# A change to a kernel

A Trainium2 kernel in raw Bass. Each change is traced through the code before it is run; then its result is given, and at the end why.

## The inputs

From the reference program:

~~~python
D_MODEL = 1024
BATCH = 1
SEQ = 1024
DEPTH = 2
GRID_W = 64
CTX_LEN = 256
HEAD_DIM = 64
ROPE_THETA = 10000.0
EPS = 1e-6
Q_BLOCK = 128
NEG_INF = -1e30
ATTN_SCALE = HEAD_DIM ** -0.5
A_HEADS = 8
A_KV_HEADS = 2
B_HEADS = 8
B_KV_HEADS = 2
B_WINDOW = 128
C_WIDTH = 512
C_CONV = 31
D_HEADS = 8
NA_KH = 8
NA_KW = 16
A_Q = A_HEADS * HEAD_DIM
A_KV = A_KV_HEADS * HEAD_DIM
B_Q = B_HEADS * HEAD_DIM
B_KV = B_KV_HEADS * HEAD_DIM
D_W = D_HEADS * HEAD_DIM
EVEN_WIDTHS = (A_Q, A_KV, A_KV, A_Q, B_Q, B_KV, B_KV, B_Q)
ODD_WIDTHS = (C_WIDTH, C_WIDTH, C_WIDTH, D_W, D_W, D_W, D_W)
EVEN_IN = sum(EVEN_WIDTHS)
ODD_IN = sum(ODD_WIDTHS)
EVEN_MIX = A_Q + B_Q
ODD_MIX = C_WIDTH + D_W
DEPTH_2 = 1
CHUNK = 64
N_MIXERS = 4
GLA_HEADS = 4
GLA_DK = (D_MODEL // 2) // GLA_HEADS
GLA_DV = D_MODEL // GLA_HEADS
GLA_GATE_RANK = 16
GLA_TAU = 16.0
GLA_IN = 2 * GLA_HEADS * GLA_DK + 2 * GLA_HEADS * GLA_DV + GLA_GATE_RANK
POOL_WINDOWS = (2, 4, 8, 16)
POOL_GROUPS = len(POOL_WINDOWS)
def setup_inputs(seed=0):
    out = dict(first_inputs(seed))
    for name, value in second_inputs(seed + 1).items():
        if name != "x":
            out[name + "_2"] = value
    return out
def setup_inputs(seed=0):
    import zlib
    import numpy as np
    out = dict(_drawn_inputs(seed))
    spreads = {}
    factors = {'mod_b': 3.976,
     'norm_g': 5.072,
     'a_q_gain': 8.0,
     'a_k_gain': 8.0,
     'b_sink': 8.0,
     'c_dw_b': 8.0,
     'c_ln_g': 7.54,
     'c_ln_b': 8.0,
     'd_rpb': 8.0,
     'ffn_norm_w_2': 4.266,
     'final_norm_w_2': 2.838,
     'gla_norm_w_2': 4.95,
     'ffn_conv_b_2': 4.321}
    for name, (base, spread) in spreads.items():
        noise = np.random.default_rng([zlib.crc32(name.encode()), seed]).standard_normal(out[name].shape)
        drawn = base * np.exp(spread * noise) if base else spread * noise
        out[name] = __import__('jax').numpy.asarray(drawn.astype(out[name].dtype))
    for name, factor in factors.items():
        out[name] = (out[name] * factor).astype(out[name].dtype)
    return out
~~~

## The kernel

This version passes the check below. Parts that the changes do not touch are left out, as marked.

~~~python
from contextlib import ExitStack
import concourse.bass as bass
from concourse import mybir
from concourse.alu_op_type import AluOpType as ALU
ACT = mybir.ActivationFunctionType
F32 = mybir.dt.float32
AX_X = mybir.AxisListType.X
P = 128
LAT, CTX, D = 1024, 256, 1024
TOK = LAT + CTX
KT = D // P
BANK = 512
SLOT = 3 * BANK
# ... lines 14 to 17 left out
GH, GDV, CHUNK, NCH = 4, 256, 64, LAT // 64
# ... lines 19 to 74 left out
def group_plan(sizes):
    items = [(g, j) for g, n in enumerate(sizes) for j in range(n)]
    first = [sum(sizes[:g]) for g in range(len(sizes) + 1)]
    steps = [dict() for _ in range(len(items) + 24)]
    at = -1
    for n, (g, j) in enumerate(items):
        steps[n]["F"] = n
        at = max(at + 1, first[g + 1] + 3)
        steps[at]["B"] = n
        steps[at + 2]["PV"] = n
        if j == 0:
            steps[first[g + 1]]["M0"] = g
            steps[first[g + 1] + 1]["M1"] = g
            steps[first[g + 1] + 1]["R0"] = g
            steps[first[g + 1] + 2]["R1"] = g
            steps[at]["NB"] = g
        if j == sizes[g] - 1:
            steps[at + 3]["OE"] = g
            steps[at + 5]["DEN"] = g
            steps[at + 7]["RC"] = g
            steps[at + 7]["MIX"] = g
            steps[at + 8]["OM"] = g
    while not steps[-1]:
        steps.pop()
    return items, first, steps
def program(nc, wall, wdown, wglr, wgate2, vec, xl_in, xc_in, consts, ropes, bmask, dmask, rpb, out):
    with ExitStack() as ctx:
# ... lines 102 to 116 left out
        DEC = sb("chunk_decay", [P, GH, NCH])
# ... lines 118 to 122 left out
        ps = ctx.enter_context(nc.psum_tensor("ps", [P, 8 * BANK], F32))
# ... lines 124 to 153 left out
        GKT = area(16384, 4, LAT)
# ... lines 155 to 159 left out
        STATE = area(40960, 2, GDV)
# ... lines 161 to 165 left out
        R_PS, KV_PS, O_PS, SSQ_PS = 0, 2 * BANK, 4 * BANK, 6 * BANK
        BLK, NBLK = 4, GH * NCH // 4
# ... lines 168 to 176 left out
        S1, S24, S3 = [v.rearrange("p (k m) -> p k m", k=4) for v in (XC[:, 1024:1536], XC[:, 1536:2048], area(40960, BANK))]
# ... lines 178 to 189 left out
        UP_FIRST = [0, 6 * BANK]
# ... lines 191 to 231 left out
        g_ready = sem("act_tiles_ready")
# ... lines 233 to 251 left out
        kv_ready = sem("chunk_kv_ready")
        st_ready = sem("state_ready")
# ... lines 254 to 317 left out
        S_T, NM_BC, PV_O, MISC = 0, 4 * BANK, 6 * BANK, 7 * BANK
# ... lines 319 to 357 left out
        D_TB = [4 * BANK, 5 * BANK]
# ... lines 359 to 374 left out
        TB, OB = 6 * BANK, 7 * BANK
        MROW = area(14336, MOD0 * P)[0:2, :]
        def mod_rows(m, n=1):
            q, r = divmod(m, 4)
            b = (TB if q == 3 else tile("mod0", "mod")[1] + q * BANK) + r * P
# ... lines 380 to 577 left out
        def _(pe):
# ... lines 579 to 690 left out
            def grid_attention(t_next):
                for s in range(2):
                    pe.wait_ge(ps_free[s], (t_next + 1 - s) // 2)
                def scores(u):
# ... lines 695 to 698 left out
                    for c, n in D_CHUNKS:
                        k0 = LAT if c == D_LOCAL else b0 + c
                        for a in range(2):
                            r = slice(64 * a, 64 * a + 64)
                            o = S_T + 2 * a * BANK + c
# ... lines 704 to 758 left out
            def soft_attention(at, t_next):
# ... lines 760 to 773 left out
                def fill(n):
# ... lines 775 to 779 left out
                    for half in range(2):
                        r = slice(64 * half, 64 * half + 64)
                        o = S_T + (2 * (n % 2) + half) * BANK
                        mm = pe.matmul(ps[:, o:o + BANK], QK[r, 4, kt * P:(kt + 1) * P], QK[r, 0:4, c0:c1],
# ... lines 784 to 786 left out
                for st, ahead in zip(at["plan"], at["plan"][1:] + [{}]):
# ... lines 788 to 801 left out
                    if "PV" in st:
# ... lines 803 to 809 left out
                        for kv in range(2):
                            for half in range(2):
                                r = slice(64 * half, 64 * half + 64)
                                o = PV_O + 256 * kv
                                heads = p[:, kv * BANK:(kv + 1) * BANK].rearrange("p (x a q) -> p x a q", x=2, a=2)[:, :, half, :]
                                mm = pe.matmul(ps[r, o:o + 256], VE[:, kt, 64 * kv:64 * kv + 64], heads,
                                               start=(j == 0 and kv == 0), stop=(j == len(groups[g]["keys"]) - 1),
# ... lines 817 to 861 left out
                    mm = pe.matmul(ps[:, o:o + 512], H[:, k, i * P:(i + 1) * P], W[:, :, k, :],
                                   start=(k == 0), stop=(k == KT - 1))
                mm.then_inc(ps_ready, 1)
            def layer_norm_sums():
                t, o = tile("od", "lnm")
                wait_slot(t)
                for j in range(4):
                    pe.wait_ge(conv_done, j + 1)
                    for c, n in lat:
                        mm = pe.matmul(ps[:, o + c:o + c + n], ONES, U[:, j, PAD + c:PAD + c + n], start=(j == 0), stop=(j == 3))
                mm.then_inc(ps_ready, 1)
            def layer_norm_squares():
                t, o = tile("od", "lnv")
                wait_slot(t)
                for j in range(4):
                    pe.wait_ge(sq_ready, SQ_BASE["ln"] + j + 1)
                    for c, n in lat:
                        mm = pe.matmul(ps[:, o + c:o + c + n], ONES, XC[:, c:c + n], start=(j == 0), stop=(j == 3))
                    if j < 3:
                        mm.then_inc(sq_used, 1)
                mm.then_inc(ps_ready, 1)
            for x, kind in enumerate(("cg", "dq", "dk", "dg")):
                for j in range(4):
                    if (kind, j) == ("dk", 0):
                        layer_norm_sums()
                    if (kind, j) == ("dk", 2):
                        layer_norm_squares()
                    product(("od", kind, j), g0 + 12 + 4 * x + j, hrow, full if kind == "dk" else lat)
            pe.wait_ge(g_ready, G_BASE["od_end"])
            grid_attention(TINDEX[("odO", "res", 0)])
            pe.wait_ge(d_mixed, QT)
            pe.wait_ge(mix_ready, 4)
            for m in range(KT):
                product(("odO", "res", m), GBASE["odO"] + m,
                        lambda k, c, n: CG[:, k, c:c + n] if k < 4 else DG[:, k - 4, c:c + n], lat)
            norm_sums("n2")
            def hg(k, c, n):
                return HG[:, k, c:c + n]
            g0 = GBASE["gla"]
            for m in range(4):
                product(("gla", "k", m), g0 + m, hg, lat, (lambda k: (h_ready, 16 + k + 1)) if m == 0 else None)
            pe.wait_ge(small_in, 32)
            t, o = tile("gla", "glr")
            wait_slot(t)
            for k in range(KT):
                for c, n in lat:
                    mm = pe.matmul(ps[0:16, o + c:o + c + n], GSMALL_Wv[:, k, :], HG[:, k, c:c + n], start=(k == 0), stop=(k == KT - 1))
            mm.then_inc(ps_ready, 1)
            pe.wait_ge(glr_ready, 1)
            for m in range(4):
                t, o = tile("gla", "z", m)
                wait_slot(t)
                for c, n in lat:
                    mm = pe.matmul(ps[:, o + c:o + c + n], GSMALL_2[:, m * P:(m + 1) * P], GLR[0:16, c:c + n], start=True, stop=True)
                mm.then_inc(ps_ready, 1)
                if m % 2 == 0:
                    for i in range(4):
                        wait_weight(g0 + 4 + 2 * m + i)
                for n in range(4 * m, 4 * m + 4):
                    i = n % QT
                    t, o = tile("gla", "v", n)
                    wait_slot(t)
                    for k in range(KT):
                        mm = pe.matmul(ps[:, o:o + 512], HG[:, k, i * P:(i + 1) * P], W[:, :, k, :],
                                       start=(k == 0), stop=(k == KT - 1))
                    mm.then_inc(ps_ready, 1)
            for h in range(GH):
                product(("gla", "q", h), g0 + 12 + h, hg, lat)
                pe.wait_ge(kd_ready, h + 1)
                if h:
                    pe.wait_ge(kt_free, h)
                for i in range(QT):
                    mm = pe.transpose(ps[:, TB + i * P:TB + (i + 1) * P], GKT[:, h, i * P:(i + 1) * P], IDENT)
                mm.then_inc(kt_ready, 1)
            tn = TINDEX[("glaO", "res", 0)]
            for s in range(2):
                pe.wait_ge(ps_free[s], (tn + 1 - s) // 2)
            pe.wait_ge(kt_free, GH)
            pe.wait_ge(g_ready, G_BASE["gla_end"])
            steps = GH * NCH
            def kv(i):
# ... lines 943 to 949 stand in the diff
                h, c = divmod(i, NCH)
                blk = i // BLK
                pe.wait_ge(st_ready, i + 1)
                if i % BLK == 0 and blk >= 2:
                    pe.wait_ge(oe_ready, blk - 1)
                for half in range(2):
                    col = O_PS + (blk % 2) * BANK + half * 256 + (c % BLK) * CHUNK
                    mm = pe.matmul(ps[:, col:col + CHUNK], STATE[:, i % 2, half * P:(half + 1) * P],
                                   GQT[:, h, c * CHUNK:(c + 1) * CHUNK], start=True, stop=True)
                mm.then_inc(o_ready, 1)
            def r_product(i):
                m, k = divmod(i, KT)
                if k == 0:
                    wait_weight(g0 + 16 + m)
                    if m:
                        pe.wait_ge(r_free, m)
                for c, n in lat:
                    mm = pe.matmul(ps[:, R_PS + c:R_PS + c + n], W[:, (g0 + 16 + m) % WSLOTS, k, :], HG[:, k, c:c + n],
                                   start=(k == 0), stop=(k == KT - 1))
                if k == KT - 1:
                    mm.then_inc(r_ready, 1)
            def head_sums(h):
                if h:
                    pe.wait_ge(gn_ms, h)
                pe.wait_ge(gn_sum, h + 1)
                for c, n in lat:
# ... lines 976 to 987 stand in the diff
            g1 = GBASE["glaO"]
            def gla_out(m, k):
                t, o = tile("glaO", "res", m)
                for c, n in lat:
                    mm = pe.matmul(ps[:, o + c:o + c + n], W[:, (g1 + m) % WSLOTS, k, :], GR[:, k, c:c + n],
                                   start=(k == 0), stop=(k == KT - 1))
                if k == KT - 1:
                    mm.then_inc(ps_ready, 1)
            wait_weight(g1)
            for k in range(6):
                pe.wait_ge(gm_ready, k + 1)
                gla_out(0, k)
            pe.wait_ge(oe_ready, NBLK)
            head_sums(3)
            wait_weight(g1 + 1)
            for k in range(6):
                gla_out(1, k)
            for m in range(2):
                for k in range(6, KT):
                    pe.wait_ge(gm_ready, k + 1)
                    gla_out(m, k)
            for m in range(2, KT):
                product(("glaO", "res", m), g1 + m, lambda k, c, n: GR[:, k, c:c + n], lat)
            norm_sums("n4")
            g0 = GBASE["up"]
            pe.wait_ge(ps_free[0], TINDEX[("glaO", "res", KT - 1)] // 2 + 1)
            for m in range(2):
                wait_weight(g0 + m)
                for k in range(KT):
                    if m == 0:
                        pe.wait_ge(h_ready, 24 + k + 1)
                    for c, n in lat:
                        o = UP_FIRST[m] + c
                        mm = pe.matmul(ps[:, o:o + n], W[:, ring_of(g0 + m) % WSLOTS, k, :], HG[:, k, c:c + n],
                                       start=(k == 0), stop=(k == KT - 1))
                mm.then_inc(up_ready, 1)
            def block_product(bank, weights, tokens, start):
                for k in range(4):
                    mm = pe.matmul(ps[:, bank * BANK:(bank + 1) * BANK], weights[:, k, :], tokens[:, k, :],
                                   start=(start and k == 0), stop=(k == 3), skip_group_check=True)
                return mm
            h11, h21, h22 = HG[:, 0:4, 0:512], HG[:, 4:8, 0:512], HG[:, 4:8, 512:1024]
            def last_part(j):
                pe.wait_ge(c2_read, 2 * j + 1)
                pe.wait_ge(w_sums, 4 * j + 4)
                block_product(up_banks(j)[2], S24, h22, False).then_inc(u_c12, 1)
            for j in range(UP_T // 2 - 1):
                g = g0 + 2 * (j + 1)
                for x in range(2):
                    wait_weight(g + x)
                a1, a2 = [W[:, ring_of(g + x) % WSLOTS] for x in range(2)]
                b = up_banks(j)
                if j == 0:
                    pe.wait_ge(ps_free[1], TINDEX[("n4", "nrm", 0)] // 2 + 1)
                elif j == 1:
                    pe.wait_ge(fc_ready, 2)
                else:
                    pe.wait_ge(c11_read, j - 1)
                block_product(b[1], a1[:, 4:8, :], h21, True)
                if j:
                    last_part(j - 1)
                if j >= 2:
                    pe.wait_ge(c2_read, 2 * (j - 2) + 2)
                block_product(b[0], a1[:, 0:4, :], h11, True).then_inc(u_c11, 1)
                if j == 0:
                    pe.wait_ge(fc_ready, 2)
                    pe.wait_ge(h_sums, 4)
                block_product(b[3], a2[:, 4:8, :], T4, True)
                pe.wait_ge(u_copied, 3 * j + 1)
                pe.wait_ge(w_sums, 4 * j + 3)
                block_product(b[0], S24, T2, False).then_inc(u_u2, 1)
                if j >= 2:
                    pe.wait_ge(c12_read, j - 1)
                block_product(b[2], S1, T1, True)
                pe.wait_ge(u_copied, 3 * j + 2)
                block_product(b[0], S3, T3, False).then_inc(u_u3, 1)
            last_part(UP_T // 2 - 2)
            for m in range(KT):
                t, o = tile("down", "res", m)
                wd = WD_FIRST if m == 0 else WD[m % 2]
# ... lines 1068 to 1081 left out
        def _(act):
# ... lines 1083 to 1147 left out
            def grid_attention():
# ... lines 1149 to 1155 left out
                def copy(u, c):
# ... lines 1157 to 1161 left out
                    act.activation(DPT[:, u % 2, c * BANK:c * BANK + n], ps[:, D_TB[tg % 2]:D_TB[tg % 2] + n], ACT.Copy)\
# ... lines 1163 to 1172 left out
            def soft_attention(at):
                ring, items = at["ring"], at["items"]
                for st in at["plan"]:
                    if "F" in st:
# ... lines 1177 to 1184 left out
                        o = S_T + 2 * (n % 2) * BANK
                        act.activation(ring[n % len(ring)], ps[:, o:o + 2 * BANK], ACT.Copy).then_inc(at["filled"], 1)
# ... lines 1187 to 1245 left out
            for m in range(4):
                evac(("gla", "k", m), GKT[:, m, :], LAT)
# ... lines 1248 to 1265 left out
            for h in range(GH):
                evac(("gla", "q", h), GQT[:, h, :], LAT, ACT.Copy, 128 ** -0.5)
                act.wait_ge(kt_ready, h + 1)
                act.activation(GKT[:, h, :], ps[:, TB:TB + LAT], ACT.Copy).then_inc(kt_free, 1)
# ... lines 1270 to 1278 left out
            for blk in range(NBLK):
                h, q = divmod(blk, 4)
                act.wait_ge(o_ready, BLK * (blk + 1))
                act.activation(gla_o(h)[:, :, q * 256:(q + 1) * 256],
                               ps[:, O_PS + (blk % 2) * BANK:O_PS + (blk % 2 + 1) * BANK].rearrange("p (a s) -> p a s", a=2), ACT.Copy)\
# ... lines 1284 to 1308 left out
            for j in range(UP_T // 2 - 1):
                i = j + 1
                b0 = up_banks(j)[0] * BANK
# ... lines 1312 to 1314 left out
                act.activation(C_FIRST[j % 2][:, 0:512], ps[:, b0:b0 + BANK], ACT.Copy).then_inc(u_copied, 1)
                gate_silu(2 * i - 2, 2 * i if j else 1)
                act.wait_ge(u_u2, j + 1)
                act.activation(C_FIRST[j % 2][:, 512:1024], ps[:, b0:b0 + BANK], ACT.Copy).then_inc(u_copied, 1)
# ... lines 1319 to 1321 left out
                act.activation(C_SECOND[:, 0:512], ps[:, b0:b0 + BANK], ACT.Copy).then_inc(u_copied, 1)
# ... lines 1323 to 1330 left out
        def _(dve):
# ... lines 1332 to 1503 left out
            def grid_attention():
                dve.wait_ge(x_saved, 16 * (KT // 2))
                def copy(u, c):
# ... lines 1507 to 1511 left out
                    dve.tensor_copy(DPT[:, u % 2, c * BANK:c * BANK + n], ps[:, D_TB[tg % 2]:D_TB[tg % 2] + n])\
                       .then_inc(d_t_free[tg % 2], 1)
                def bias_and_maximum(u, a):
                    g, h = u // 4, 2 * (u % 4) + a
                    o = S_T + 2 * a * BANK
# ... lines 1517 to 1532 left out
                for s in range(PAIRS + 5):
                    if s >= 7 and s % 4 == 3:
                        g = s // 4 - 1
                        dve.wait_ge(d_pv, 4 * g + 4)
                        dve.tensor_tensor(gated(g), ps[:, PV_O:PV_O + BANK].rearrange("p (m q) -> p m q", m=4), gated(g), ALU.mult)\
# ... lines 1538 to 1540 left out
                        dve.tensor_tensor(gated(g), ps[:, MISC:MISC + BANK].rearrange("p (m q) -> p m q", m=4), gated(g), ALU.mult)\
# ... lines 1542 to 1555 left out
            def soft_attention(at):
# ... lines 1557 to 1566 left out
                def maximum(n):
# ... lines 1568 to 1570 left out
                    o = S_T + 2 * (n % 2) * BANK
# ... lines 1572 to 1581 left out
                    dve.tensor_tensor(top, ps[:, o:o + 2 * BANK], one, ALU.max).then_inc(at["maxed"], 1)
                for st in at["plan"]:
                    if "OE" in st:
# ... lines 1585 to 1587 left out
                        dve.tensor_tensor(gv, ps[:, PV_O:PV_O + BANK].rearrange("p (m q) -> p m q", m=4), gv, ALU.mult)\
# ... lines 1589 to 1600 left out
                    for half in range(2):
# ... lines 1602 to 1606 left out
                        dve.tensor_reduce(nm[:, 4 * half:4 * half + 4],
                                          ps[:, MISC:MISC + BANK].rearrange("p (h k) -> p h k", h=4), AX_X, ALU.max,
# ... lines 1609 to 1616 left out
                    if "OM" in st:
# ... lines 1618 to 1621 left out
                        dve.tensor_tensor(gv, ps[:, MISC:MISC + BANK].rearrange("p (m q) -> p m q", m=4), gv, ALU.mult)\
                           .then_inc(at["mixed"], 1)
                    if "F" in st and at["is_masked"][st["F"]]:
                        n = st["F"]
                        g, j = items[n]
                        o = S_T + 2 * (n % 2) * BANK
                        s = ps[:, o:o + 2 * BANK].rearrange("p (h q) -> p h q", h=HEADS)
# ... lines 1629 to 1671 left out
            dve.wait_ge(late_mod_read, 4)
            residual("evO", 0, "n1")
            dve.wait_ge(late_mod_read, 4 + KT)
            finish_mod(1, 24, MODRAW[:, :, :])
            norm("n1")
            dve.wait_ge(u_zero, 2)
            for j in range(4):
                t, o = ready("od", "cv", j)
                dve.wait_ge(sig_ready, j + 1)
                dve.tensor_tensor(U[:, j, PAD:PAD + LAT], ps[:, o:o + LAT], SG, ALU.mult).then_inc(ps_free[t % 2], 1)
                dve.wait_ge(ps_free[t % 2], t // 2 + 1)
                dve.engine_nop().then_inc(u_done, 1)
            for j in range(4):
                acc = XC[:, (j % 2) * LAT:(j % 2 + 1) * LAT]
                if j >= 2:
                    dve.wait_ge(conv_done, j - 1)
                w = VOFF["conv_w"] + CONV * j
                link(dve.tensor_scalar(acc, U[:, j, 0:LAT], V[:, w:w + 1], vcol("conv_b", j), ALU.mult, ALU.add))
                for k in range(1, CONV):
                    link(dve.scalar_tensor_tensor(acc, U[:, j, k:k + LAT], V[:, w + k:w + k + 1], acc, ALU.mult, ALU.add))
                dve.tensor_copy(U[:, j, PAD:PAD + LAT], acc).then_inc(conv_done, 1)
            t, o = ready("od", "lnm")
            for j in range(4):
                dve.scalar_tensor_tensor(U[:, j, PAD:PAD + LAT], ps[:, o:o + LAT], -1.0 / 512, U[:, j, PAD:PAD + LAT],
                                         ALU.mult, ALU.add).then_inc(ln_sub, 1)
            dve.wait_ge(ln_sub, 4)
            dve.engine_nop().then_inc(ps_free[t % 2], 1)
            t, o = ready("od", "lnv")
            mean_square("ln", 0, o, t, XC[:, LAT:2 * LAT], LAT, 512)
            for j in range(4):
                dve.tensor_tensor(U[:, j, PAD:PAD + LAT], U[:, j, PAD:PAD + LAT], XC[:, LAT:2 * LAT], ALU.mult).then_inc(ln_mul, 1)
            for j in range(4):
                dve.wait_ge(ln_act, j + 1)
                dve.wait_ge(g_ready, G_BASE["cg"] + j + 1)
                dve.tensor_tensor(CG[:, j, :], CG[:, j, :], U[:, j, PAD:PAD + LAT], ALU.mult).then_inc(mix_ready, 1)
            dve.wait_ge(mix_ready, 4)
            dve.wait_ge(g_ready, G_BASE["od_end"])
            link(dve.memset(ZERO, 0.0))
            grid_attention()
            residual("odO", 1, "n2")
            two_norms()
            dve.wait_ge(pool_done, 2)
            for m in range(4):
                t, o = ready("gla", "z", m)
                if m:
                    dve.wait_ge(kd_ready, m)
                link(dve.tensor_scalar(S01[:, 0, :], ps[:, o:o + LAT], vcol("gate_b", m), None, ALU.add))
                dve.engine_nop().then_inc(ps_free[t % 2], 1)
                dve.engine_nop().then_inc(zb_ready, 1)
                dve.wait_ge(sp_ready, m + 1)
                link(dve.scalar_tensor_tensor(S01[:, 1, :], S01[:, 0, :], 0.0, S01[:, 1, :], ALU.min, ALU.subtract))
                link(dve.tensor_tensor_scan(S01[:, 0, :], SMASK, S01[:, 1, :], 0.0, ALU.mult, ALU.add))
                gs = S01[:, 0, :].rearrange("p (c s) -> p c s", s=CHUNK)
                dve.tensor_tensor(S01[:, 1, :].rearrange("p (c s) -> p c s", s=CHUNK),
                                  gs[:, :, CHUNK - 1:CHUNK].to_broadcast([P, NCH, CHUNK]), gs, ALU.subtract).then_inc(gc_ready, 1)
                dve.wait_ge(ge_ready, m + 1)
                dve.wait_ge(g_ready, G_BASE["od_end"] + m + 1)
                dve.tensor_tensor(GKT[:, m, :], GKT[:, m, :], S01[:, 1, :], ALU.mult).then_inc(kd_ready, 1)
            def head_add(h):
                dve.wait_ge(gn_sq, 2 * h + 2)
                dve.tensor_tensor(S01[:, 0, :], S01[:, 0, :], SQ_B, ALU.add).then_inc(gn_sum, 1)
            def head_mean(h):
                dve.wait_ge(gn_ps, h + 1)
                if h:
                    dve.wait_ge(gm_ready, 2 * h)
                dve.tensor_scalar(S01[:, 1, :], ps[:, SSQ_PS:SSQ_PS + LAT], 1.0 / GDV, EPS, ALU.mult, ALU.add).then_inc(gn_ms, 1)
            def head_reciprocal(h, quarter):
                dve.wait_ge(gn_sd, h + 1)
                rs = S01[:, 1, quarter * 256:(quarter + 1) * 256]
                dve.reciprocal(rs, rs).then_inc(gn_rs, 1)
            def head_mix(h, j):
                dve.wait_ge(gn_rs, 4 * h + 4)
                x = gla_o(h)[:, j, :]
                link(dve.scalar_tensor_tensor(x, x, vcol("gla_g", 2 * h + j), S01[:, 1, :], ALU.mult, ALU.mult))
                dve.wait_ge(r_free, 2 * h + j + 1)
                dve.tensor_tensor(GR[:, 2 * h + j, :], GR[:, 2 * h + j, :], x, ALU.mult).then_inc(gm_ready, 1)
            for i in range(GH * NCH):
                h, c = divmod(i, NCH)
                dve.wait_ge(kv_ready, i + 1)
                if i >= 2:
                    dve.wait_ge(o_ready, i - 1)
                if i:
                    dve.wait_ge(st_ready, i)
                kv = ps[:, KV_PS + (i % 2) * BANK:KV_PS + (i % 2) * BANK + GDV]
                if c == 0:
                    dve.tensor_copy(STATE[:, i % 2, :], kv).then_inc(st_ready, 1)
# ... lines 1758 to 1771 stand in the diff
            head_mean(3)
            for quarter in range(4):
                head_reciprocal(3, quarter)
            for j in range(2):
                head_mix(3, j)
            residual("glaO", None, "n4")
            norm("n4", "ffn_g", lambda k: HG[:, k, :])
            dve.wait_ge(x_saved, 16 * KT)
            h11, h12, h21, h22 = HG[:, 0:4, 0:512], HG[:, 0:4, 512:1024], HG[:, 4:8, 0:512], HG[:, 4:8, 512:1024]
            dve.tensor_tensor(T1, h12, h11, ALU.subtract).then_inc(h_sums, 1)
            dve.wait_ge(h_sums, 1)
            dve.tensor_tensor(T2, h22, T1, ALU.subtract).then_inc(h_sums, 1)
            dve.wait_ge(h_sums, 2)
            dve.tensor_tensor(T4, T2, h21, ALU.subtract).then_inc(h_sums, 1)
            dve.tensor_tensor(T3, h22, h12, ALU.subtract).then_inc(h_sums, 1)
            def conv(m, src, done):
                i = up_ffn(m)
                dve.wait_ge(fa_ready, done)
                link(dve.scalar_tensor_tensor(FACC[:, m % 4, 1:LAT], src[:, 0:LAT - 1], vcol("ffn_w", 3 * i + 1),
                                              FACC[:, m % 4, 1:LAT], ALU.mult, ALU.add))
                dve.scalar_tensor_tensor(FACC[:, m % 4, 2:LAT], src[:, 0:LAT - 2], vcol("ffn_w", 3 * i),
                                         FACC[:, m % 4, 2:LAT], ALU.mult, ALU.add).then_inc(fc_ready, 1)
                dve.wait_ge(fc_ready, done)
            def gate_product(i):
                dve.wait_ge(fs_ready, i + 1)
                dve.tensor_tensor(ACTV[:, i, :], FACC[:, 2 * i % 4, :], FACC[:, (2 * i + 1) % 4, :], ALU.mult).then_inc(fm_ready, 1)
            for m in range(2):
                conv(m, ps[:, UP_FIRST[m]:UP_FIRST[m] + LAT], m + 1)
            for j in range(UP_T // 2 - 1):
                i = j + 1
                b0, b1, b2, b3 = [ps[:, x * BANK:(x + 1) * BANK] for x in up_banks(j)]
                dve.wait_ge(u_copied, 3 * j + 1)
                c = C_FIRST[j % 2]
                dve.tensor_tensor(c[:, 0:512], b1, c[:, 0:512], ALU.add).then_inc(c11_read, 1)
                gate_product(i - 1)
                dve.wait_ge(u_copied, 3 * j + 3)
                dve.tensor_tensor(C_SECOND[:, 512:1024], b2, C_SECOND[:, 0:512], ALU.add).then_inc(c2_read, 1)
                dve.wait_ge(c2_read, 2 * j + 1)
                dve.tensor_tensor(C_SECOND[:, 0:512], C_SECOND[:, 0:512], b3, ALU.subtract).then_inc(c2_read, 1)
                conv(2 * i + 1, C_SECOND, 2 * i + 1)
                dve.wait_ge(u_c12, j + 1)
                dve.wait_ge(u_copied, 3 * j + 2)
                dve.tensor_tensor(c[:, 512:1024], b2, c[:, 512:1024], ALU.add).then_inc(c12_read, 1)
                conv(2 * i, c, 2 * i + 2)
            gate_product(UP_T // 2 - 1)
            residual("down", None, "n5")
            norm("n5", "out_g", lambda k: XL[:, k, :])
def kernel(**inputs):
    import numpy as np
    import concourse.bacc as bacc
    from concourse.bass_utils import run_bass_kernel_spmd as run
    x = {k: np.asarray(v) for k, v in inputs.items()}
    def tiles(w):
        k, m = w.shape
        return w.reshape(k // P, P, m // P, P).transpose(2, 1, 0, 3).reshape(m // P, P, k)
    def cols(v):
        return v.reshape(-1, P).T
    even = x["ev_w_in"][0]
    parts = {}
    at = 0
    for name, width in (("aq", 512), ("ak", 128), ("av", 128), ("ag", 512), ("bq", 512), ("bk", 128), ("bv", 128), ("bg", 512)):
        parts[name] = even[:, at:at + width]
        at += width
    order = np.concatenate([np.arange(h * DH, (h + 1) * DH) for t in range(4) for h in (t, t + 4)])
    ev = {s: np.concatenate([parts[s + "q"][:, order], parts[s + "k"], parts[s + "v"], parts[s + "g"]], axis=1) for s in "ab"}
    od = tiles(x["od_w_in"][0])
    cv, cgl, cg, dq, dk, dv, dg = (od[4 * i:4 * i + 4] for i in range(7))
    gla = tiles(x["gla_w_in_2"][0][:, :3072])
    up = tiles(x["ffn_w_up_2"][0])
    mod0, evb = tiles(x["mod_w"][0]), tiles(ev["b"])
    wall = np.concatenate([
        mod0[:MOD0], tiles(ev["a"]), evb[:6],
        np.concatenate([evb[6:, None], mod0[MOD0:].reshape(4, 2, P, D)], axis=1).reshape(-1, P, D),
        np.concatenate([tiles(x["ev_w_out"][0])[:, None], tiles(x["mod_w"][1]).reshape(KT, 3, P, D)], axis=1).reshape(-1, P, D),
        np.stack([t for pair in zip(cgl, cv) for t in pair]), dv, cg, dq, dk, dg, tiles(x["od_w_out"][0]),
        gla[4:8], gla[8:16], gla[0:4], gla[16:24], tiles(x["gla_w_out_2"][0]),
        np.stack([t for pair in zip(up[:DOWN_K], up[DOWN_K:]) for t in pair])])
    wdown = tiles(x["ffn_w_down_2"][0])
    wglr = x["gla_w_in_2"][0][:, 3072:].reshape(KT, P, 16).transpose(1, 0, 2).reshape(P, KT * 16)
    vec = np.concatenate([
# ... lines 1852 to 1898 left out
~~~

## The check

Each version is built for the chip and then run in the instruction-level simulator with its race detector on. The run must end, and the outputs must be finite and agree with the reference within bounds. A version can fail by a data race, a semaphore race, a deadlock, NaN or inf, wrong values, a read of memory that it has not written, or a refusal by the build. The simulator fills memory that was never written with NaN and refuses most reads of bytes that still belong to an earlier tile.

## Change 1, to the kernel above

~~~diff
--- before.py
+++ after.py
@@ -943,7 +943,7 @@
                 h, c = divmod(i, NCH)
                 r = 64 * (c % 2)
                 if i >= 2:
-                    pe.wait_ge(st_ready, i - 1)
+                    pe.wait_ge(st_ready, i - i % 2)
                 pe.matmul(ps[:, KV_PS + (i % 2) * BANK:KV_PS + (i % 2) * BANK + GDV], GKT[r:r + 64, h, (c // 2) * P:(c // 2 + 1) * P],
                           GV[r:r + 64, c // 2, h * GDV:(h + 1) * GDV], start=True, stop=True).then_inc(kv_ready, 1)
             def chunk_out(i):
@@ -976,12 +976,14 @@
                     mm = pe.matmul(ps[:, SSQ_PS + c:SSQ_PS + c + n], ONES, S01[:, 0, c:c + n], start=True, stop=True)
                 mm.then_inc(gn_ps, 1)
             kv(0)
+            kv(1)
             for i in range(steps):
-                if i + 1 < steps:
+                r_product(i)
+                if i % 2 and i + 2 < steps:
                     kv(i + 1)
-                r_product(i)
+                    kv(i + 2)
                 chunk_out(i)
-                if i % NCH == 8 and i >= NCH:
+                if i % NCH == 9 and i >= NCH:
                     head_sums(i // NCH - 1)
             pe.wait_ge(r_free, 8)
             pe.wait_ge(oe_ready, NBLK - 1)
@@ -1758,14 +1760,15 @@
                 else:
                     dve.scalar_tensor_tensor(STATE[:, i % 2, :], STATE[:, (i - 1) % 2, :], DEC[:, h, c:c + 1], kv,
                                              ALU.mult, ALU.add).then_inc(st_ready, 1)
-                if h and c == 7:
+                if h and c == 8:
                     head_add(h - 1)
                 if h and c == 10:
                     head_mean(h - 1)
-                if h and c >= 12:
+                if h and c in (12, 14):
                     head_reciprocal(h - 1, c - 12)
-                if h > 1 and c in (1, 3):
-                    head_mix(h - 2, c // 2)
+                    head_reciprocal(h - 1, c - 11)
+                if h > 1 and c in (2, 4):
+                    head_mix(h - 2, c // 2 - 1)
             for j in range(2):
                 head_mix(2, j)
             head_add(3)
~~~

### Trace

1. The hunks.
- Hunk 1: the wait in `kv(i)` goes from `st_ready >= i - 1` to `st_ready >= i - i % 2`. It guards PSUM banks 2 and 3 (`KV_PS + (i % 2) * BANK`, with `KV_PS = 2 * BANK`).
- Hunk 2: `kv(1)` joins `kv(0)` before the loop. `kv` is issued in pairs on odd trips, after `r_product(i)`. `head_sums` moves from c = 8 to c = 9. It touches `kv_ready`, `st_ready`, `gn_sum`, `gn_ms`, `gn_ps` and banks 6 and 7.
- Hunk 3, on DVE: `head_add` moves from c = 7 to c = 8, `head_reciprocal` is paired at c = 12 and 14, `head_mix` moves to c = 2 and 4. It touches `S01`, `GR`, `gn_sq`, `gn_sd`, `gn_rs`, `gm_ready`, `r_free`.
No new buffer, shape or operand appears.

2. Are all `kv` steps issued? `steps = 4 * 16 = 64`. The prologue gives 0 and 1. Trip 1 gives `kv(2)`, `kv(3)`. Trip 31 gives 32 and 33. Trip 61 has 63 < 64 and gives 62 and 63. Trip 63 has 65, not below 64, and gives none. That is 64 matmuls in ascending order, so `kv_ready` reaches 64 and DVE's `wait_ge(kv_ready, i + 1)` still names `kv(i)`. The Trainium skill, "PSUM — Partial Sum Buffer", states that matmuls start and complete in program order.

3. Is a KV bank overwritten while DVE reads it? `kv(i)` reuses the bank read by DVE step i - 2, whose completion makes `st_ready = i - 1`. For even i the new wait is i: `kv(2)` waits for 2, `kv(32)` for 32, `kv(62)` for 62. For odd i it is i - 1: `kv(3)` waits for 2, `kv(63)` for 62. Both are at least i - 1, so reuse is covered. `kv(1)` has no wait and writes bank 3 for the first time in this phase, after the same `ps_free`, `kt_free` and `g_ready` waits as `kv(0)`. In the old order it followed `kv(0)` with nothing between, so PE's stream is identical up to there.

4. `kv(i + 1)` and `kv(i + 2)` are now adjacent on PE. They use rows `r = 0` and `r = 64`, which are different row tiles. The Trainium skill, "PSUM — Partial Sum Buffer", warns that different row tiles must not write one bank at once. `kv(2)` writes columns 1024 to 1280 (bank 2), and `kv(3)` writes 1536 to 1792 (bank 3). The banks differ, and each matmul has `start=True` in its own bank.

5. Can the stronger wait be met? On trip 1 PE waits for `st_ready >= 2` before `chunk_out(1)`. DVE step 1 needs `kv_ready >= 2` (prologue) and `st_ready >= 1`, with no `o_ready` wait since i < 2. It is met. On trip 3 `kv(4)` needs DVE step 3 done. That step needs `kv_ready >= 4` (trip 1), `o_ready >= 2` (`chunk_out(1)`, trip 1) and `st_ready >= 3`. Step 2 needs `kv_ready >= 3` and `o_ready >= 1`. In general PE on trip i already waited for `st_ready >= i + 1` inside `chunk_out(i)`. The new wait on odd trips is the same value, placed after `r_product(i)`, so no PE increment lies between the two places except `kv_ready` for later steps. DVE step i must therefore not depend on `kv(i + 1)` or `kv(i + 2)`; it waits only for `kv_ready >= i + 1`. On trip 61 the value is 62, and step 61 needs `kv_ready >= 62`, given on trip 59.

6. `STATE` slots. DVE step i writes `STATE[:, i % 2, :]` after `o_ready >= i - 1`, which is `chunk_out(i - 2)` finished. `chunk_out(i)` reads after `st_ready >= i + 1`. These lines are unchanged and `chunk_out` keeps its order, so the counts keep their meaning.

7. `head_add` and `head_sums` for h = 1. DVE runs `head_add(0)` after step 24, waiting for `gn_sq >= 2`. The ACT lines that raise `gn_sq` are left out. The printed ACT loop copies block 3 after `o_ready >= 16`. PE runs `head_sums(0)` after `chunk_out(25)`, waiting for `gn_sum >= 1`. Does DVE reach `head_add(0)` without PE passing that point? It needs only step 24, and PE has already seen `st_ready >= 26`, which comes after `head_add(0)` in DVE's program. PE's progress before DVE's `gn_sq` wait is no smaller than before: DVE at step 24 has `o_ready >= 23`, and PE can proceed through `chunk_out(24)`. The move is one step later on both sides.

8. `head_mean(0)` stays after step 26 and waits for `gn_ps >= 1`. PE's path to `head_sums(0)` on trip 25: `r_product(25)`, `kv(26)` and `kv(27)` at `st_ready >= 26`, `chunk_out(25)` at 26, then `gn_sum >= 1`. All need only DVE steps up to 25, which precede `head_mean(0)`. No cycle forms. `r_product(24)` waits for `r_free >= 3`, as its unchanged line says; that follows `r_product(23)`, and the ACT lines behind it are left out. For h = 2, `head_sums(1)` on trip 41 waits for `gn_ms >= 1`, raised after step 26, which keeps the write to banks 6 and 7 behind DVE's read. For h = 3, trip 57 needs `gn_ms >= 2` (step 42) and `gn_sum >= 3` (step 56).

9. Reciprocals. At c = 12 the quarters are 0 and 1; at c = 14 they are 2 and 3. All four run once per head, so `gn_rs` reaches 4, 8, 12 in the loop and 16 in the tail. Each waits for `gn_sd >= h + 1`. The adjacent pair works on columns 0 to 256 and 256 to 512 of `S01[:, 1, :]`, which are disjoint, so neither reads what the other writes. First use is still at c = 12.

10. `head_mix`. c = 2 gives `2 // 2 - 1 = 0`; c = 4 gives 1. For h = 2, `head_mix(0, 0)` runs after step 34 and `head_mix(0, 1)` after step 36; for h = 3 after steps 50 and 52. `gn_rs >= 4` was reached after step 30, and 8 after step 46. `r_free >= 1, 2, 3, 4` belong to products ending on trips 7, 15, 23, 31. `gm_ready` rises in the order 0, 1, 2, 3. `head_mean(1)` after step 42 needs `gm_ready >= 2`, complete after step 36, and `head_mean(2)` after step 58 needs 4, complete after step 52. That wait keeps the overwrite of `S01[:, 1, :]` behind the mix.

11. Does the later mix let ACT overwrite `gla_o(h)` early, or stall it? The definition of `gla_o` and the rest of ACT's loop are left out. The printed lines bound the stall: `chunk_out` at block start waits for `oe_ready >= blk - 1`. Head 2's first block is 8, first required at block 10, trip 40 (`oe_ready >= 9`). Both mixes of head 0 end after step 36, which needs `o_ready >= 35` and `kv_ready >= 37`, both given before trip 40. `head_add(1)` after step 40 needs PE only through trip 39. Every semaphore is raised the same number of times, in the same order.

12. Weighing. No printed line shows a race, a missing write or a cycle, and the arithmetic is unchanged. The riskiest new access is the back-to-back pair `kv(i + 1)`, `kv(i + 2)` into banks 2 and 3. Its reuse of the banks is closed by `pe.wait_ge(st_ready, i - i % 2)`, which equals i + 1 for both on odd trip i and covers both DVE reads; the two row tiles are kept apart by the different banks (step 4). The remaining doubt lies in the unprinted ACT waits. The version is expected to pass.

Verdict before the run: it passes the check (chance of passing: 88 in 100).

### Result

The version passed the check. It also gave the right result on a Trainium2 chip.

## Why change 1 passed

A near version failed with a data race:

~~~text
PsumBankConflict: PSUM bank conflict (core 0): PE WRITE(ps) and the earlier PE WRITE(ps) both use PSUM bank 2, partitions 0-31, and nothing orders them: the earlier instruction is PE instruction #4589 and engine PE is only synchronized with PE instructions through #4588. PSUM collision: two Tensor Engine matmuls from different row tiles (stationary operands at SBUF partitions 0 and 64, tiling mode 64x128) write the same PSUM bank quadrant (partitions 0-127 and 0-127) without ordering. The PE array runs different row tiles of one tiling mode concurrently; on trn2 this is NRT error 1004 (PSUM_COLLISION) at 4 or more fp32 columns per matmul and silently wrong sums at 1-2 columns.
[cut]
~~~

From that version to this one (the hunks that bear on the fault; 3 others are left out):

~~~diff
--- before.py
+++ after.py
@@ -943,8 +943,7 @@
                 h, c = divmod(i, NCH)
                 r = 64 * (c % 2)
-                if i >= 4:
-                    pe.wait_ge(st_ready, i - i % 2 - 2)
-                o = KV_PS + (i // 2 % 2) * BANK + (i % 2) * GDV
-                pe.matmul(ps[:, o:o + GDV], GKT[r:r + 64, h, (c // 2) * P:(c // 2 + 1) * P],
+                if i >= 2:
+                    pe.wait_ge(st_ready, i - i % 2)
+                pe.matmul(ps[:, KV_PS + (i % 2) * BANK:KV_PS + (i % 2) * BANK + GDV], GKT[r:r + 64, h, (c // 2) * P:(c // 2 + 1) * P],
                           GV[r:r + 64, c // 2, h * GDV:(h + 1) * GDV], start=True, stop=True).then_inc(kv_ready, 1)
             def chunk_out(i):
~~~

The exposed spot is the adjacency of `kv` matmuls on PE, which is new for every pair after the first. `kv(0)`, `kv(1)` and every later pair `kv(i + 1)`, `kv(i + 2)` issue with no wait between them that orders one behind the other. Their stationary operands start at `r = 64 * (c % 2)`, that is partitions 0 and 64, so they are different row tiles.

The Trainium skill, "PSUM — Partial Sum Buffer", states that different row tiles may not access one bank at the same time, and that software has to keep them apart. The output offset `KV_PS + (i % 2) * BANK` does this: even steps write columns 1024 to 1280 in bank 2, odd steps 1536 to 1792 in bank 3. Reuse of a bank sits behind `pe.wait_ge(st_ready, i - i % 2)`, which is never below i - 1.

The near version packed a pair into one bank with `o = KV_PS + (i // 2 % 2) * BANK + (i % 2) * GDV`. There `kv(0)` wrote columns 1024 to 1280 and `kv(1)` 1280 to 1536, both in bank 2. The message reports bank 2 and operands at partitions 0 and 64, and names the earlier write as #4589; the pair is likely `kv(0)` and `kv(1)`. The columns are disjoint, yet the message reports the conflict by bank and quadrant, and the skill page states that a different address in one bank and quadrant still collides.

The trace in hindsight. The forecast was right. Step 4 decided it: it saw the two row tiles side by side and checked that their banks differ, the property the near version gave up. Steps 3 and 5 closed bank reuse and the stronger wait.



Steps 7, 8 and 11 rested on left-out lines: the increments of `gn_sq`, `r_free` and `oe_ready`, and the definition of `gla_o`. The completed run with the race detector on settles that doubt for the check, and the chip run separately gave the right result.

To carry over. When a reordering puts two matmuls next to each other on PE, compare the start partitions of their stationary operands. If they are different row tiles, compute the PSUM bank of each output, since different columns of one bank do not separate them.
